# A change to a kernel

A Trainium2 kernel in raw Bass. Each change is traced through the code before it is run; then its result is given, and at the end why.

## The inputs

From the reference program:

~~~python
D_MODEL = 1024
BATCH = 1
SEQ = 512
DEPTH = 1
GRID_W = 64
CTX_LEN = 256
D_A = D_MODEL
HEAD_A = 64
H_A = D_A // HEAD_A
R_W = 64
R_A = 64
R_G = 128
SHIFT_W = 3
GN_EPS = 64e-5
D_B = D_MODEL
CHUNK = 128
G_B = 8
C_B = D_B // G_B
N_EXP = 16
CAP_FACTOR = 2
D_FF = 2 * D_MODEL
N_RWKV = 3 * D_A + 2 * R_W + 2 * R_A + R_G
N_IN = N_RWKV + 2 * D_B + 2 * D_MODEL
ALPHA = (2 * DEPTH) ** 0.25
BETA = (8 * DEPTH) ** -0.25
LN_EPS = 1e-5
_first_inputs = first_inputs
_narrow_inputs = first_inputs
DEPTH_2 = 2
N_EVEN = (DEPTH_2 + 1) // 2
N_ODD = DEPTH_2 // 2
EPS = 1e-6
DA_HEADS = 4
DA_HEAD_DIM = 64
DA_WIDTH = DA_HEADS * 2 * DA_HEAD_DIM
Q_BLOCK = 128
T5_BUCKETS = 32
T5_MAX_DIST = 128
LRU_WIDTH = D_MODEL // 2
LRU_BLOCKS = 8
LRU_BLOCK = LRU_WIDTH // LRU_BLOCKS
CONV_W = 4
CONV_PAD = (2, 1)
LRU_C = 8.0
EVEN_IN = 4 * DA_WIDTH + 2 * LRU_WIDTH
EVEN_MIX = DA_WIDTH + LRU_WIDTH
NA_HEADS = 16
NA_HEAD_DIM = 64
NA_WIDTH = NA_HEADS * NA_HEAD_DIM
NA_WIN_R = 8
NA_WIN_C = 16
def setup_inputs(seed=0):
    out = dict(first_inputs(seed))
    for name, value in second_inputs(seed + 1).items():
        if name != "x":
            out[name + "_2"] = value
    return out
def setup_inputs(seed=0):
    import zlib
    import numpy as np
    out = dict(_drawn_inputs(seed))
    spreads = {}
    factors = {'ada_b_2': 6.959,
     'norm_g_2': 8.0,
     'final_g_2': 8.519,
     't5_table_2': 8.0,
     'da_lam_2': 8.0,
     'da_subln_g_2': 8.0,
     'lru_conv_b_2': 8.0,
     'lru_w_a_2': 3.358,
     'lru_b_a_2': 47.69,
     'lru_b_x_2': 8.0,
     'na_rpb_2': 8.0}
    for name, (base, spread) in spreads.items():
        noise = np.random.default_rng([zlib.crc32(name.encode()), seed]).standard_normal(out[name].shape)
        drawn = base * np.exp(spread * noise) if base else spread * noise
        out[name] = __import__('jax').numpy.asarray(drawn.astype(out[name].dtype))
    for name, factor in factors.items():
        out[name] = (out[name] * factor).astype(out[name].dtype)
    return out
~~~

## The kernel

This version passes the check below. Parts that the changes do not touch are left out, as marked.

~~~python
from contextlib import ExitStack
import concourse.bass as bass
import numpy as np
from concourse import mybir
F32 = mybir.dt.float32
ALU = mybir.AluOpType
ACT = mybir.ActivationFunctionType
AX = mybir.AxisListType
P = 128
T, TC, D = 512, 256, 1024
TA = T + TC
KT = D // P
# ... lines 13 to 34 left out
        self.bank = [stack.enter_context(nc.psum_tensor(f"bank{i}", [P, 512], F32)) for i in range(8)]
# ... lines 36 to 51 left out
def start_at_one(nc, sems):
    with nc.Block() as block:
        @block.sync
        def _(sp):
            for sem in sems.values():
# ... lines 57 to 104 left out
class Conditioning:
# ... lines 106 to 110 left out
        self.row = k.sb(name + "_row", [P, 2, self.W], s)
# ... lines 112 to 139 left out
    def move_row(self, act, i):
# ... lines 141 to 143 left out
        act.activation(self.row[:, i % 2, :], self.k.bank[self.row_banks[i % 2]][:], ACT.Copy).then_inc(self.row_moved, 1)
    def add_bias(self, dve, chunks, at, bias):
        per = self.W // P
# ... lines 147 to 154 left out
        per = self.W // P
        self.out = bank[:, 0:per * len(chunks)]
        self.w = k.sb("ws_w", [P, 2, KT // 2, self.W], s)
        self.sums = k.sb("ws_sums", [P, self.SUMS, self.W], s)
# ... lines 159 to 192 left out
        per = self.W // P
# ... lines 194 to 200 left out
        per, which = self.W // P, self.chunks[chunks[0]][2]
# ... lines 202 to 205 left out
def stage_modulated_norm(k, hT, w_low, low_loaded, masks):
# ... lines 207 to 209 left out
    S = {n: k.sem("n1_" + n) for n in names}
    own_d, own_p = k.sem("n1_dve"), k.sem("n1_pool")
    with ExitStack() as s, nc.Block() as block:
# ... lines 213 to 222 left out
        sc = k.sb("sc", [P, KT, 3], s)
# ... lines 224 to 245 left out
        def _(act):
# ... lines 247 to 253 left out
            for j in range(KT):
                act.wait_ge(S["turned"], 2 * j + 2)
                act.wait_ge(S["scaled"], 1)
                act.activation(hT[:, j, T:TA], k.bank[2 + 2 * (j % 2)][:, 0:TC], ACT.Identity,
                               scale=sc[:, j, 1:2], bias=k.mod[:, j, 1:2]).then_inc(S["moved_c"], 1)
# ... lines 259 to 312 left out
    mm, shift_done = (k.sem("lr_" + x) for x in "mm shift_done".split())
# ... lines 314 to 347 left out
STEPS = TA // HEAD
CTX_STEPS = TC // HEAD
LEVELS = 5
MASK_COPIES = 5
def scan_masks(k, s):
    return dict(
        cum=k.sb("m_cum", [P, 2, 2, P], s),
        part=k.sb("m_part", [P, 2, 2, 2, HEAD], s),
# ... lines 356 to 378 left out
    def keep(view, base, pattern, mult, fill=0.0, op=ALU.is_ge):
# ... lines 380 to 385 left out
        for part in range(2):
# ... lines 387 to 403 left out
def copy_scan_masks(sp, m):
    lower, upper = slice(0, HEAD), slice(HEAD, P)
    sp.wait_ge(m["made"], 1)
    sp.dma_start(m["part"][upper], m["part"][lower]).then_inc(m["copied"], 16)
# ... lines 408 to 413 left out
class Scratch:
# ... lines 415 to 418 left out
    def take(self, pe, *what):
        n, R = len(self.nth), len(self.banks)
        self.nth[what] = n
        if n >= R:
            pe.wait_ge(self.moved[n % R], n // R)
        return self.banks[n % R]
    def fill(self, last, *what):
        last.then_inc(self.filled[self.nth[what] % len(self.banks)], 1)
# ... lines 427 to 432 left out
    def settled(self, eng, *what):
        n, R = self.nth[what], len(self.banks)
        eng.wait_ge(self.moved[n % R], n // R + 1)
def stage_scan(k, hT, th, da, sg, ya, spare, m, first_chunk, first_loaded):
    nc, A = k.nc, k.A
    bank = k.bank
# ... lines 439 to 442 left out
    S = {n: k.sem("scan_" + n) for n in names}
    own_d, own_p = k.sem("scan_dve"), k.sem("scan_pool")
    H = [slice(HEAD * h, HEAD * h + HEAD) for h in range(2)]
    O = H[::-1]
    XS, CS = slice(TC, TA), slice(0, TC)
    SEGMENTS = (CS, XS)
    GROUPS = STEPS // 4
    with ExitStack() as s:
# ... lines 451 to 464 left out
        bt = k.sb("bt", [P, 2, TA], s)
        kt = k.sb("kt", [P, 2, TA], s)
        sig = k.sb("sig", [P, 2, TA // P, P], s)
        qr = k.sb("qr", [P, 2, 2, 2, TA], s)
# ... lines 469 to 472 left out
        px = k.sb("px", [P, STEPS - CTX_STEPS, 2, 2, 2, HEAD], s)
        pc = k.sb("pc", [P, CTX_STEPS, 2, 2, HEAD], s)
        X = k.sb("X", [P, 2, 8, HEAD], s)
        XT = k.sb("XT", [P, GROUPS, 8, HEAD], s)
        pm = k.sb("pm", [P, 8, HEAD], s)
        tokK = k.sb("tokK", [P, STEPS, 2, HEAD], s)
        Z = k.sb("Z", [P, 2, 2, HEAD], s)
# ... lines 480 to 484 left out
        tokV = per_step(flat[:, 0:2 * TA])
        tokB = per_step(flat[:, 2 * TA:4 * TA])
        sqj = flat[:, 4 * TA:5 * TA]
        U = flat[:, 5 * TA:5 * TA + P].rearrange("p (d c) -> p d c", d=2)
        rn = flat[:, 5 * TA + P:5 * TA + 2 * P].rearrange("p (d c) -> p d c", d=2)
# ... lines 490 to 495 stand in the diff
        taps = A["shift_conv"][0, :, 0:3 * D].rearrange("w (s n c) -> n w s c", s=3, n=KT)
        vec = lambda name: A[name].rearrange("l (n c) -> n l c", c=P)
        r_k = A["r_k"][0].rearrange("(n h) c -> n (h c)", h=2)
# ... lines 499 to 503 left out
        live = lambda j: 0 <= j < KT
        cs = lambda n: slice(HEAD * n, HEAD * n + HEAD)
        TURNS = range(-1, KT + 1)
        level_no = lambda j, g, l: (j * GROUPS + g) * LEVELS + l + 1
        step_no = lambda j, n: j * STEPS + n + 1
        z_no = lambda j, n: j * (STEPS - 1) + n + 1
        z_scaled_no = lambda j, n: j * (STEPS - 2) + n
        y_no = lambda j, n: j * (STEPS - CTX_STEPS) + n - CTX_STEPS + 1
        K_X, K_V, R_X, V_X = range(4)
# ... lines 513 to 521 left out
        def part(n, d, l, i):
            if n < CTX_STEPS:
                return pc[:, n, d, l, :]
            return px[:, n - CTX_STEPS, d, l, i, :]
        @block.tensor
        def _(pe):
# ... lines 528 to 556 left out
            def project(j, which, piece):
                if not live(j):
                    return
                if piece == 0:
# ... lines 561 to 566 left out
                    if proj_no(j, which) > 1:
                        pe.wait_ge(S["shift"], shift_no(j, which - 1) if which else shift_no(j - 1, V_X))
# ... lines 569 to 588 left out
            def spread_inverse(j):
# ... lines 590 to 592 left out
                for i in range(2):
                    o = sc.take(pe, "inverse", j, i)
                    for t in range(4 * i, min(4 * i + 4, NT)):
                        last = mm(o[:, (t - 4 * i) * P:(t - 4 * i + 1) * P], sqj[:, t * P:t * P + P], k.ident[:], start=True, stop=True)
                    sc.fill(last, "inverse", j, i)
            def cumulate(j, t):
# ... lines 599 to 604 left out
                o = sc.take(pe, "cum", j, t)
                for d in range(2):
                    if t < NC_:
                        tile = NX + t if d == 0 else NT - 1 - t
                    else:
                        tile = t - NC_ if d == 0 else NT - 1 - t
# ... lines 611 to 639 stand in the diff
                elif name == "B":
                    pe.wait_ge(S["be_done"], 2 * j + (g > 0) + 1)
                else:
                    pe.wait_ge(S["ke_done"], 2 * j + (g > 0) + 1)
                return sc.take(pe, "tok" + name, j, g)
            def turn_tokens(o, name, g, q):
                n, d = 4 * g + q // 2, q % 2
                src = (vjr if d else vj)[:, cs(n)] if name == "V" else (bt if name == "B" else kt)[:, d, cs(n)]
                for h in H:
                    last = mm(o[h, cs(q)], src[h], m["id64"][h], start=True, stop=True)
# ... lines 650 to 657 left out
            def multiply(j, g, q):
                for h, c in zip(H, O):
                    last = mm(INV[c, cs(q)], part(4 * g + q // 2, q % 2, 0, 0)[h], X[h, (j * GROUPS + g) % 2, q, :], start=True, stop=True)
                return last
            def product_ready(j, g, l):
                if l == 0:
                    sc.settled(pe, "x0", j, g)
                if level_no(j, g, l) > 1:
                    pe.wait_ge(S["x_done"], level_no(j, g, l) - 1)
            def product(j, g, l, sj, before, n):
                inverse, values, keys = live(j), live(sj) and before is not None and before >= CTX_STEPS, n is not None and n < STEPS - 1 and live(sj)
                if inverse:
                    product_ready(j, g, l)
                if values:
                    values_ready(sj, before)
                for q in range(8):
                    if inverse:
# ... lines 675 to 696 stand in the diff
                if live(j):
                    pe.wait_ge(S["mask"], level_no(j, g, LEVELS - 1))
                if live(tj):
                    pe.wait_ge(S["xt0_done"], tj * GROUPS + tg + 1)
                    o = sc.take(pe, "x0", tj, tg)
                for q in range(8):
                    if live(j):
                        for c in O:
                            last = mm(INVT[c, q * HEAD // 2:(q + 1) * HEAD // 2], pm[c, q, :], XT[c, g, q, HEAD // 2:HEAD], start=True, stop=True)
                    if live(tj):
                        for h, c in zip(H, O):
                            turned = mm(o[h, cs(q)], XT[c, tg, q, :], m["id64"][c], start=True, stop=True)
                if live(j):
                    last.then_inc(S["corr"], 1)
                if live(tj):
                    sc.fill(turned, "x0", tj, tg)
            def correct(j, g, l):
                if not live(j):
                    return
                pe.wait_ge(S["mask"], level_no(j, g, l))
                b, w = 2 << l, HEAD // 2
                into = lambda bank, half, q: bank[half, q * w:q * w + w].rearrange("p (n i) -> p n i", i=b)
                for q in range(8):
                    for h, c in zip(H, O):
                        mm(into(INV, h, q), XT[c, g, q, :], blocks(pm[c, q, :], b, 0), start=True, stop=True)
# ... lines 722 to 751 stand in the diff
                pe.wait_ge(S["r_neg"], step_no(j, n))
                if n % 4 == 0:
# ... lines 754 to 760 stand in the diff
                    pe.wait_ge(S["z_done"], z_no(j, n) - 1)
                if n % 4 == 0:
                    sc.settled(pe, "tokK", j, n // 4)
                    sc.settled(pe, "tokV", j, n // 4)
            def carry(j, n, d):
                for h in H:
                    mm(DZ[h, cs(d)], tokK[h, n, d, :], tokV[h, n, d, :], start=(d == 0), stop=False, skip_group_check=True)
            def read_out(j, n):
# ... lines 769 to 773 left out
                if n < STEPS - 1:
                    for d in range(2):
                        for h in H:
                            last = mm(DZ[h, cs(d)], tokB[h, n, d, :], U[h, d, :], start=False, stop=True, skip_group_check=True)
# ... lines 778 to 781 left out
            def read_values(j, n, d, i):
                t = (STEPS - 1 - n) if d else n - CTX_STEPS
                left, right = ((Z[:, n % 2, d, :], qr[:, j % 2, 1, d, cs(n)]),
                               (tokV[:, n, d, :], part(n, d, 1, 1)),
                               (U[:, d, :], part(n, d, 0, 1)))[i]
                for h in H:
                    last = mm(Y[h, cs(t)], left[h], right[h], start=(n == CTX_STEPS and d == 0 and i == 0), stop=(i == 2), skip_group_check=True)
                return last
# ... lines 790 to 809 left out
            def spread_rstd(j):
                if not live(j):
                    return
                pe.wait_ge(S["rstd_wide"], j + 1)
                o = sc.take(pe, "rstd", j)
                for t in range(NX):
                    last = mm(o[:, t * P:t * P + P], ysq[:, t * P:t * P + P], k.ident[:], start=True, stop=True)
                sc.fill(last, "rstd", j)
            def gate(j):
                if live(j):
                    pe.wait_ge(S["g_loaded"], 16 * (j + 1))
                    o = sc.take(pe, "gate", j)
                    sc.fill(mm(o[:], g2j[:], sg[:], start=True, stop=True), "gate", j)
            def beside(j, at):
# ... lines 824 to 826 left out
                if at == (0, 0, 1):
                    project(b, K_X, 0)
                if at == (0, 1, 0):
                    project(b, K_X, 1)
# ... lines 831 to 844 stand in the diff
                    rates(b, 2)
                    to_tokens(j, "B", 0)
                if at == (0, 4, 0):
                    to_tokens(j, "K", 0)
                    decays(b, 0)
                if at == (0, 4, 1):
                    center(a)
                    decays(b, 1)
                    decays(b, 2)
# ... lines 854 to 872 stand in the diff
                if at == (1, 3, 1):
                    project(b, R_X, 1)
                if at == (1, 4, 1):
                    project(b, R_X, 2)
# ... lines 877 to 887 left out
                if at == (2, 2, 1):
                    scores(b, 0)
                    scores(b, 2)
# ... lines 891 to 900 left out
            BESIDE = {(0, 0): ("V", 0), (1, 0): ("V", 1), (1, 1): ("B", 1), (1, 2): ("K", 1), (1, 3): ("V", 2), (1, 4): ("B", 2),
                      (2, 0): ("K", 2)}
            for j in TURNS:
                for s in range(3):
                    sj, n = steps_of(j, s)
# ... lines 906 to 919 stand in the diff
                            solve(sj, n + l)
                            correct(j, s, l)
                            read_out(sj, n + l)
# ... lines 923 to 926 left out
        def _(sp):
# ... lines 928 to 954 left out
            for b in range(1, KT + 1):
# ... lines 956 to 965 left out
                if live(b):
                    sp.wait_ge(S["proj"], proj_no(b - 1, K_V))
# ... lines 968 to 977 left out
        def _(act):
            f = act.activation
            col = lambda j, c: pcol[:, j % 3, c:c + 1]
# ... lines 981 to 989 stand in the diff
                    f(U, RU[:, P:2 * P].rearrange("p (d v) -> p d v", d=2), ACT.Copy).then_inc(S["u_done"], 1)
            def rate(j, i):
                if not live(j):
                    return
                o = sc.read(act, "rate", j, i)
                if i == 0:
                    act.wait_ge(S["par_done"], j + 1)
                    if j:
                        act.wait_ge(S["be_done"], 2 * j)
                if i == 0:
                    last = f(ra[:, 0, XS], o[:], ACT.Sigmoid, bias=col(j, 14))
                elif i == 1:
# ... lines 1002 to 1040 left out
            def square(j):
                if live(j):
                    act.wait_ge(S["shift"], shift_no(j, K_V))
                    f(sqj, kj[:], ACT.Square, scale=col(j, 9)).then_inc(S["sq_done"], 1)
# ... lines 1045 to 1048 left out
            def widen(j):
                if live(j):
                    act.wait_ge(S["ss_inv"], j + 1)
                    f(sqj.rearrange("p (n c) -> p n c", c=HEAD), length[:].rearrange("p t h -> p (t h)").unsqueeze(2).to_broadcast([P, 2 * NT, HEAD]),
                      ACT.Copy).then_inc(S["inverse_wide"], 1)
            def blend(j):
                if live(j):
# ... lines 1056 to 1058 left out
                    f(kt[:], ra[:], ACT.Identity, scale=col(j, 10), bias=col(j, 16)).then_inc(S["t1_done"], 1)
# ... lines 1060 to 1069 left out
            def copy_y(j):
                if live(j):
                    act.wait_ge(S["y_mm"], y_no(j, STEPS - 1))
                    if j:
                        sc.settled(act, "gate", j - 1)
                    f(yj[:], Y[:], ACT.Copy).then_inc(S["y_copied"], 1)
# ... lines 1076 to 1088 left out
            def beside(j, at):
# ... lines 1090 to 1110 left out
                    deviation(a)
                if at == (1, 0, 1):
                    widen_rstd(a)
                if at == (1, 1, 0):
# ... lines 1115 to 1125 stand in the diff
                if at == (1, 4, 1):
                    x0(j, 2)
                    widen(b)
                if at == (2, 0, 0):
# ... lines 1130 to 1146 left out
            def widen_rstd(j):
                if live(j):
                    act.wait_ge(S["rstd_done"], j + 1)
                    f(ysq[:].rearrange("p (n c) -> p n c", c=HEAD), rstd[:].unsqueeze(2).to_broadcast([P, 2 * NX, HEAD]),
                      ACT.Copy).then_inc(S["rstd_wide"], 1)
            for j in TURNS:
                for s in range(3):
                    sj, n = steps_of(j, s)
# ... lines 1155 to 1162 left out
        def _(pool):
# ... lines 1164 to 1166 left out
            def xt0(j, g):
                if not live(j):
                    return
                pool.wait_ge(S["part_moved"], j * GROUPS + g + 1)
# ... lines 1171 to 1173 left out
                pool.wait_ge(own_p, j * GROUPS + g + 1)
                tt(o, o, wide(m["id64"][:]), ALU.add).then_inc(S["xt0_done"], 1)
            def new_k(j):
# ... lines 1177 to 1179 left out
                pool.wait_ge(S["shift"], shift_no(j, K_V))
                tt(kt[:, 0, :], kt[:, 0, :], kj[:], ALU.mult)
                tt(kt[:, 1, CS], kt[:, 1, CS], kj[:, CS][:, ::-1], ALU.mult)
                tt(kt[:, 1, XS], kt[:, 1, XS], kj[:, XS][:, ::-1], ALU.mult).then_inc(S["kf_done"], 1)
            def scaled_k(j, seg):
# ... lines 1185 to 1190 left out
                tt(kt[:, :, c], kt[:, :, c], bt[:, :, c], ALU.mult).then_inc(S["ke_done"], 1)
            def r_times_k(j):
                if not live(j):
                    return
                pool.wait_ge(S["rr_done"], j + 1)
                pool.wait_ge(S["ke_done"], 2 * j + 2)
# ... lines 1197 to 1201 left out
                tt(rkr[:, j % 2, :], qr[:, j % 2, 1, 0, XS], kt[:, 0, XS], ALU.mult).then_inc(S["rk_done"], 1)
            def reverse_v(j, seg):
                if not live(j):
                    return
                pool.wait_ge(S["shift"], shift_no(j, (K_V, V_X)[seg]))
# ... lines 1207 to 1221 left out
        def _(dve):
# ... lines 1223 to 1225 left out
            def mask(j, g, l):
                if live(j):
                    dve.wait_ge(S["prod"], level_no(j, g, l))
                    tt(pm[:], INV[:].rearrange("p (q t) -> p q t", q=8), m["level"][:, l, :].unsqueeze(1).to_broadcast([P, 8, HEAD]),
                       ALU.mult).then_inc(S["mask"], 1)
            def update(j, g, l):
                if not live(j):
                    return
                dve.wait_ge(S["corr"], level_no(j, g, l))
# ... lines 1235 to 1240 left out
                tt(x, x, z(INVT), ALU.subtract).then_inc(S["x_done"], 1)
            def state(j, n):
                if live(j) and n < STEPS - 1:
                    scale = lambda n: g2[:, j % 2, :, n:n + 1].to_broadcast([P, 2, HEAD])
                    new = Z[:, (n + 1) % 2]
                    dve.wait_ge(S["z_mm"], z_no(j, n))
                    if n == 0:
                        dve.wait_ge(S["g2_done"], j + 1)
                        tt(new, DZ.rearrange("p (d v) -> p d v", d=2), scale(n), ALU.mult).then_inc(S["z_done"], 1)
# ... lines 1250 to 1254 left out
                    if n + 1 < STEPS - 1:
                        dve.wait_ge(S["z_done"], z_no(j, n))
                        tt(ZG, new, scale(n + 1), ALU.mult).then_inc(S["z_scaled"], 1)
# ... lines 1258 to 1263 left out
            def shift(j, which):
                if not live(j):
                    return
                dve.wait_ge(S["proj"], proj_no(j, which))
                mine = Steps(dve, S["shift"], shift_no(j, which - 1) if which else SHIFTED * j)
                taps_of = lambda i: [col(j, 3 * t + i) for t in range(3)]
                if which == K_X:
                    if j:
                        dve.wait_ge(S["ke_done"], 2 * j)
                    shifted(mine, dve, [(kj[:, XS], PROJ[:], T)], taps_of(1))
                elif which == K_V:
                    if j:
                        sc.settled(dve, "tokV", j - 1, 0)
                    parts_ = ((kj[:, CS], PROJ[:, 0:TC], taps_of(1)), (vj[:, CS], PROJ[:, TC:2 * TC], taps_of(2)))
                    for dst, z, w in parts_:
                        mine.then(ts(dst, z, w[1], None, ALU.mult))
                    mine.settle()
                    for dst, z, w in parts_:
                        mine.then(stt(dst[:, 1:TC], z[:, 0:TC - 1], w[0], dst[:, 1:TC], ALU.mult, ALU.add))
                    mine.settle()
                    for dst, z, w in parts_:
                        mine.then(stt(dst[:, 0:TC - 1], z[:, 1:TC], w[2], dst[:, 0:TC - 1], ALU.mult, ALU.add))
                    mine.settle()
                elif which == R_X:
                    shifted(mine, dve, [(rj[:], PROJ[:], T)], taps_of(0))
                else:
                    if j:
                        sc.settled(dve, "tokV", j - 1, 1)
                        sc.settled(dve, "tokV", j - 1, 2)
                    shifted(mine, dve, [(vj[:, XS], PROJ[:], T)], taps_of(2))
# ... lines 1294 to 1297 left out
            def parts(j, n):
                if not live(j):
                    return
                z = sc.read(dve, "score", j, n)
                if n >= CTX_STEPS:
                    if j:
                        dve.wait_ge(S["y_mm"], y_no(j - 1, n))
                    last = tt(px[:, n - CTX_STEPS].rearrange("p d l i t -> p (d l i t)"), z[:],
                              m["part"][:].rearrange("p d l i t -> p (d l i t)"), ALU.mult)
                else:
                    if j:
                        dve.wait_ge(S["z_mm"], z_no(j - 1, n + 1))
                    for i in range(2):
                        last = tt(pc[:, n + i], z[:, 4 * HEAD * i:4 * HEAD * (i + 1)].rearrange("p (d l t) -> p d l t", d=2, l=2),
                                  m["part"][:, :, :, 0, :], ALU.mult)
                sc.free(last, "score", j, n)
# ... lines 1314 to 1337 left out
            def scaled_b(j, seg):
                if live(j):
                    dve.wait_ge(S["ke_done"], 2 * j + seg + 1)
                    c = SEGMENTS[seg]
                    tt(bt[:, :, c], bt[:, :, c], ra[:, :, c], ALU.mult).then_inc(S["be_done"], 1)
            def scaled_q(j, seg):
# ... lines 1344 to 1349 stand in the diff
                if not live(j):
                    return
                for t in range(NC_, NT):
                    sc.settled(dve, "cum", j, t)
                own.then(tt(qr[:, j % 2, 1, 0, XS], qr[:, j % 2, 1, 0, XS], rj[:], ALU.mult))
                by_step = lambda v: v.rearrange("p (n t) -> p n t", t=HEAD)
                tt(by_step(qr[:, j % 2, 1, 1, XS]), by_step(rj[:])[:, ::-1, :], by_step(qr[:, j % 2, 0, 1, XS])[:, :, ::-1],
                   ALU.mult).then_inc(S["rr_done"], 1)
            def decay_over_step(j):
                if live(j):
                    sc.settled(dve, "cum", j, NT - 1)
                    tt(g2[:, j % 2], eh[:, :, 0:STEPS - 1], eh[:, :, 1:STEPS], ALU.mult).then_inc(S["g2_done"], 1)
# ... lines 1362 to 1374 left out
            def gated(j):
                if live(j):
                    z = sc.read(dve, "gate", j)
                    dve.wait_ge(S["yn_done"], j + 1)
# ... lines 1379 to 1410 stand in the diff
                if at == (2, 0, 1):
                    unit_k(b)
                if at == (2, 1, 0):
                    shift(b, R_X)
                if at == (2, 1, 1):
                    rate_times_kk(b)
                if at == (2, 2, 0):
                    scaled_b(b, 0)
                    scaled_q(b, 0)
                if at == (2, 2, 1):
                    parts(b, 0)
                    parts(b, 2)
                if at == (2, 3, 0):
                    decay_over_step(b)
                if at == (2, 3, 1):
# ... lines 1426 to 1434 stand in the diff
                    for l in range(LEVELS):
                        mask(j, s, l)
                        beside(j, (s, l, 0))
                        update(j, s, l)
                        if l < 4:
                            state(sj, n + l)
# ... lines 1441 to 1443 left out
    bank = k.bank
# ... lines 1445 to 1456 left out
    at = {o[:2]: i for i, o in enumerate(outs)}
# ... lines 1458 to 1466 left out
    S = {n: k.sem("mg_" + n) for n in names}
# ... lines 1468 to 1477 left out
        row = k.sb("gt1_row", [P, D], s)
# ... lines 1479 to 1679 left out
def stage_route(k, x1, xn, aff, affinity, ring, w_in):
    nc, A, bank = k.nc, k.A, k.bank
    names = """w_in stats std sc2_made rows_mm rows_moved normed turned moved_a moved_d logits shifted e_done aff_done a_turned
        a_moved stored""".split()
    S = {n: k.sem("rt_" + n) for n in names}
    own_d = k.sem("rt_dve")
    with ExitStack() as s, nc.Block() as block:
# ... lines 1687 to 1703 left out
        def _(act):
            for i in range(4):
                act.wait_ge(S["rows_mm"], i + 1)
                act.activation(rows[:, i // 2, 512 * (i % 2):512 * (i % 2) + 512], bank[4 + i][:], ACT.Copy).then_inc(S["rows_moved"], 1)
            act.wait_ge(S["stats"], NX + 1)
            act.activation(rs[:], mv[:, :, 1], ACT.Sqrt, bias=eps[:, 0:1]).then_inc(S["std"], 1)
            for j in range(0, KT, 2):
                act.wait_ge(S["turned"], j + 1)
                act.activation(hT[:, j, :], bank[j][:], ACT.Copy).then_inc(S["moved_a"], 1)
# ... lines 1713 to 1773 left out
def stage_experts(k, x1, xn, aff, affinity, ring, w_in, hT, ev_w, ev_loaded):
    nc, A, bank = k.nc, k.A, k.bank
# ... lines 1776 to 1779 left out
    S = {n: k.sem("ex_" + n) for n in names}
# ... lines 1781 to 1783 left out
    with ExitStack() as s, nc.Block() as block:
# ... lines 1785 to 1789 left out
        part = k.sb("ex_part", [P, 3, NX, 2], s)
# ... lines 1791 to 1801 left out
        row = k.sb("gt2_row", [P, D], s)
# ... lines 1803 to 1943 left out
        def _(act):
            def gathered(q):
                for half in range(2):
                    act.wait_ge(S["gathered"], 2 * q + half + 1)
                    act.activation(xe[:, 4 * half:4 * half + 4, :].rearrange("p a c -> p (a c)"), bank[GATHER[half]][:],
                                   ACT.Copy).then_inc(S["gx_moved"], 1)
            def turned(q, f):
                act.wait_ge(S["hid_turned"], q * NF + f + 1)
                act.activation(hidT[:, 4 * f:4 * f + 4, :].rearrange("p a c -> p (a c)"), bank[TURN[f]][:],
                               ACT.Copy).then_inc(S["hidT_made"], 1)
            gathered(0)
            for q in range(PAIRS):
# ... lines 1956 to 1960 left out
                if q < PAIRS - 1:
                    act.wait_ge(S["gathered"], 2 * q + 3)
                    act.activation(xe[:, 0:4, :].rearrange("p a c -> p (a c)"), bank[GATHER[0]][:], ACT.Copy).then_inc(S["gx_moved"], 1)
                turned(q, 0)
                if q < PAIRS - 1:
                    act.wait_ge(S["gathered"], 2 * q + 4)
                    act.activation(xe[:, 4:8, :].rearrange("p a c -> p (a c)"), bank[GATHER[1]][:], ACT.Copy).then_inc(S["gx_moved"], 1)
# ... lines 1968 to 1972 left out
            def root_of_square(t):
# ... lines 1974 to 1976 left out
                act.activation(ss[:, t:t + 1], ss[:, t:t + 1], ACT.Sqrt, scale=1.0 / D, bias=eps[:, 1:2]).then_inc(S["root"], 1)
            def unit_rows(t):
                act.wait_ge(S["inverse"], t + 1)
                act.activation(xn[:, t, :], x1[:, t, :], ACT.Copy, scale=ss[:, t:t + 1]).then_inc(S["xn_made"], 1)
# ... lines 1981 to 1997 left out
        def _(dve):
# ... lines 1999 to 2009 left out
            def ranks(q):
# ... lines 2011 to 2025 left out
                dve.tensor_tensor(rank[:], part[:, 0], part[:, 2], ALU.add).then_inc(S["ranked"], 1)
# ... lines 2027 to 2115 left out
def stage_rms_mod(k, x, hT, layer, by_columns=False):
    nc, bank = k.nc, k.bank
    base = 48 + 24 * layer
    S = {n: k.sem(f"rms{layer}_" + n) for n in "eps_made square std normed turned moved_d moved_a gain_made".split()}
# ... lines 2120 to 2125 left out
    with ExitStack() as s, nc.Block() as block:
# ... lines 2127 to 2131 left out
        def _(act):
# ... lines 2133 to 2136 left out
            act.activation(ss[:], ss[:], ACT.Sqrt, scale=1.0 / D, bias=eps[:, 0:1]).then_inc(S["std"], 1)
# ... lines 2138 to 2169 left out
def stage_project_out(k, mixT, x, w_out, layer, ahead=()):
    nc, bank = k.nc, k.bank
    base = 48 + 24 * layer + 2 * KT
    S = {n: k.sem(f"po{layer}_" + n) for n in "w1_in diag_made row_mm row_moved made gated".split()}
# ... lines 2174 to 2176 left out
    with ExitStack() as s, nc.Block() as block:
        w = k.sb(f"po{layer}_w", [P, 2, KT, 512], s)
        diag = k.sb(f"po{layer}_diag", [P, KT, P], s)
        row = k.sb(f"po{layer}_row", [P, 2, 512], s)
        part = k.sb(f"po{layer}_part", [P, 2, 512], s)
# ... lines 2182 to 2209 left out
        def _(dve):
# ... lines 2211 to 2217 left out
            for i in range(2 * NX):
                h, n = i // NX, i % NX
                dve.wait_ge(S["made"], i + 1)
                dve.tensor_tensor(part[:, i % 2, :], bank[i % 6][:], row[:, h, :], ALU.mult).then_inc(S["gated"], 1)
# ... lines 2222 to 2224 left out
def stage_even_mixer(k, hT, mixT, w, w_loaded, retired):
    nc, A, bank = k.nc, k.A, k.bank
# ... lines 2227 to 2230 left out
    S = {n: k.sem("ev_" + n) for n in names}
# ... lines 2232 to 2238 left out
    with ExitStack() as s, nc.Block() as block:
# ... lines 2240 to 2327 left out
        def _(pe):
# ... lines 2329 to 2347 left out
            def score(j, n):
                if n == 0:
                    pe.wait_ge(S["qkv_moved"], 1 + j * 3 + 2)
                pe.wait_ge(S["scored"], 1 + j * 8 + 2 * n)
# ... lines 2352 to 2363 left out
            def values(j, n):
# ... lines 2365 to 2414 left out
        def _(act):
# ... lines 2416 to 2419 left out
            f(sp_t[:, 1, :], sp_t[:, 0, :], ACT.Exp, scale=-1.0).then_inc(S["small_in"], 1)
# ... lines 2421 to 2423 left out
            def move_xb(t):
                act.wait_ge(S["proj"], 1 + t * 6 + 1)
                act.wait_ge(S["conv_done"], 1 + t)
                f(xp[:, 2:2 + T], bank[0][:], ACT.Copy).then_inc(S["xb_moved"], 1)
# ... lines 2428 to 2433 left out
            def gates(j):
# ... lines 2435 to 2440 left out
                for d in range(2):
                    f(a[:, d, :], gate[:, d, :], ACT.Exp, scale=cols[:, 9 + d:10 + d]).then_inc(S["a_done"], 1)
                for d in range(2):
                    f(th[:, d, :], gate[:, d, :], ACT.Tanh, scale=cposj[:, d:d + 1]).then_inc(S["tanh_done"], 1)
# ... lines 2445 to 2449 left out
            def moved(j, n):
                act.wait_ge(S["attn_turned"], 1 + j * 4 + n + 1)
                act.wait_ge(S["pv"], 1 + j * 4 + max(n - 1, 0))
                f(attnT[:, n % 2, :], bank[4][:], ACT.Copy).then_inc(S["attnT_moved"], 1)
            def step(j, more):
# ... lines 2455 to 2478 left out
                f(ss[:], ss[:], ACT.Sqrt, scale=1.0 / P, bias=eps[:, 0:1]).then_inc(S["std"], 1)
# ... lines 2480 to 2486 left out
        def _(dve):
# ... lines 2488 to 2523 left out
            def score(own, j, n):
                view = bias[:, j, T - P - n * P:2 * T - P - n * P]
                for m in range(2):
                    dve.wait_ge(S["logits"], 1 + j * 8 + 2 * n + m + 1)
                    stt(l[:, n % 2, m, :], bank[2 + m][:], HEAD ** -0.5, view, ALU.mult, ALU.add).then_inc(S["scored"], 1)
                dve.wait_ge(S["scored"], 1 + j * 8 + 2 * n + 2)
# ... lines 2530 to 2593 left out
def stage_odd_mixer(k, hT, mixT, w, w_loaded):
    nc, A, bank = k.nc, k.A, k.bank
# ... lines 2596 to 2598 left out
    S = {n: k.sem("na_" + n) for n in names}
# ... lines 2600 to 2615 left out
    with ExitStack() as s, nc.Block() as block:
# ... lines 2617 to 2653 left out
        def _(pool):
# ... lines 2655 to 2678 left out
            with pool.Fori(1, PAIRS // 2) as i:
                for p in range(2):
                    pool.wait_ge(bias_in[p], i * 256 + 256)
                    pool.wait_ge(S["scored"], 1 + i * 16 + 8 * p - 8)
                    add_mask(p)
        @block.tensor
        def _(pe):
# ... lines 2686 to 2708 left out
            def score(j, p, n):
                if n == 0:
                    pe.wait_ge(S["qk_moved"], 1 + j * 2 + 2)
                pe.wait_ge(S["scored"], 1 + j * 8 + 2 * n)
# ... lines 2713 to 2715 left out
            def turn(j, n):
                for h in range(2):
                    pe.wait_ge(S["p_done"], 1 + j * 8 + 2 * n + h + 1)
                    pe.wait_ge(S["pT_moved"], 1 + j * 8 + 2 * max(n - 1, 0) + (h + 1 if n else 0))
                    for c, (at, size, _, half) in enumerate(CHUNKS[n]):
                        o, keys = bank[4 + h][rows_of(half), c * P:c * P + P], l[:, n % 2, h, at:at + size]
# ... lines 2722 to 2726 left out
            def values(j, p, n):
# ... lines 2728 to 2759 left out
        def _(act):
            f = act.activation
            def move_v(j, p):
                act.wait_ge(S["proj"], 1 + j * 4 + 3)
                f(v[:, p].rearrange("p n c -> p (n c)"), bank[2][:], ACT.Copy).then_inc(S["v_moved"], 1)
# ... lines 2765 to 2804 left out
        def _(dve):
# ... lines 2806 to 2819 left out
            def score(own, j, p, n):
                for h in range(2):
# ... lines 2822 to 2824 left out
                    stt(z, bank[h][:, 0:width(n)], HEAD ** -0.5, masked[:, p, h, FORM[n], 0:width(n)], ALU.mult, ALU.add).then_inc(S["scored"], 1)
                    dve.wait_ge(S["scored"], 1 + j * 8 + 2 * n + h + 1)
# ... lines 2827 to 2862 left out
def stage_final(k, x, out):
    nc, A = k.nc, k.A
    S = {n: k.sem("fin_" + n) for n in "g_in eps_made square std scaled done stored".split()}
    own_d = k.sem("fin_dve")
    with ExitStack() as s, nc.Block() as block:
# ... lines 2868 to 2879 left out
        def _(act):
# ... lines 2881 to 2884 left out
            act.activation(ss[:], ss[:], ACT.Sqrt, scale=1.0 / D, bias=eps[:, 0:1]).then_inc(S["std"], 1)
# ... lines 2886 to 2956 left out
~~~

## The check

Each version is built for the chip and then run in the instruction-level simulator with its race detector on. The run must end, and the outputs must be finite and agree with the reference within bounds. A version can fail by a data race, a semaphore race, a deadlock, NaN or inf, wrong values, a read of memory that it has not written, or a refusal by the build. The simulator fills memory that was never written with NaN and refuses most reads of bytes that still belong to an earlier tile. The race detector takes semaphore waits and drains, with what follows from them, as order. Queue order serves between TensorE's matmuls and transposes, except in the row-tile case below; on another engine it does not order a compute instruction's write after an earlier compute instruction's read, whatever the distance. It also counts as data races, when nothing orders them, two engines on one PSUM bank and 32-partition quadrant, reads included; two matmuls from different row tiles of one tiling mode into one bank and quadrant; and two Pool instructions in which different Q7 cores both read or both write the same 16 partitions, the cores being counted from each operand's start partition. A wait on an engine's compute instruction covers its earlier compute instructions. Most reads of SBUF or PSUM bytes last written under another tensor's name are refused, padding included.

## Change 1, to the kernel above

~~~diff
--- before.py
+++ after.py
@@ -490,6 +490,7 @@
         ZG = k.sb("ZG", [P, 2, HEAD], s)[:]
         Y, RU, INV, INVT, PROJ = (bank[i] for i in range(5))
         DZ = RU[:, 2 * P:3 * P]
+        RIGHT = INVT[:, 2 * P:3 * P]
         sc = Scratch(k, "scratch", bank[5:8])
         block = s.enter_context(nc.Block())
         w_rkv = A["w_in"][0, :, 0:3 * D].rearrange("(i p) (s n c) -> p i s n c", p=P, s=3, n=KT)
@@ -611,29 +612,27 @@
                     last = mm(o[:, 2 * P * d:2 * P * d + 2 * P], sig[:, d, tile, :], m["cum"][:, d].rearrange("p i t -> p (i t)"),
                               start=True, stop=True)
                 sc.fill(last, "cum", j, t)
+            def scores_ready(j, seg):
+                pe.wait_ge(S["ke_done"], 2 * j + seg + 1)
+                pe.wait_ge(S["be_done"], 2 * j + seg + 1)
+                pe.wait_ge(S["q_done"], 2 * j + seg + 1)
             def scores(j, n):
                 if not live(j):
                     return
-                seg = n >= CTX_STEPS
-                if n in (0, CTX_STEPS):
-                    pe.wait_ge(S["ke_done"], 2 * j + seg + 1)
-                    pe.wait_ge(S["be_done"], 2 * j + seg + 1)
-                    pe.wait_ge(S["q_done"], 2 * j + seg + 1)
-                o = sc.take(pe, "score", j, n)
-                if seg:
-                    z = o[:].rearrange("p (d l i t) -> p d l i t", d=2, l=2, i=2)
+                if n == 0:
+                    scores_ready(j, 0)
+                z = sc.take(pe, "score", j, n)[:].rearrange("p (n d l t) -> p n d l t", n=2, d=2, l=2)
+                for i in range(2):
                     for d in range(2):
                         for l, left in enumerate((bt, kt)):
                             for h in H:
-                                last = mm(z[h, d, l], left[h, d, cs(n)], qr[h, j % 2, :, d, cs(n)], start=True, stop=True)
-                else:
-                    z = o[:].rearrange("p (n d l t) -> p n d l t", n=2, d=2, l=2)
-                    for i in range(2):
-                        for d in range(2):
-                            for l, left in enumerate((bt, kt)):
-                                for h in H:
-                                    last = mm(z[h, i, d, l], left[h, d, cs(n + i)], qr[h, j % 2, 0, d, cs(n + i)], start=True, stop=True)
+                                last = mm(z[h, i, d, l], left[h, d, cs(n + i)], qr[h, j % 2, 0, d, cs(n + i)], start=True, stop=True)
                 sc.fill(last, "score", j, n)
+            def score_part(o, j, n, d, l):
+                z = o[:].rearrange("p (d l i t) -> p d l i t", d=2, l=2, i=2)
+                for h in H:
+                    last = mm(z[h, d, l], (bt, kt)[l][h, d, cs(n)], qr[h, j % 2, :, d, cs(n)], start=True, stop=True)
+                return last
             def take_tokens(j, name, g):
                 if name == "V":
                     pe.wait_ge(S["vr_done"], 2 * j + (g > 0) + 1)
@@ -675,22 +674,32 @@
                         last = multiply(j, g, q)
                         if q == 7:
                             last.then_inc(S["prod"], 1)
-                    if values and q < 6:
-                        y = read_values(sj, before, q // 3, q % 3)
+                    if values and q not in (5, 6):
+                        i = min(q, 5)
+                        y = read_values(sj, before, i // 3, i % 3)
+                        if i == 5:
+                            y.then_inc(S["y_mm"], 1)
+                    if keys and q in (5, 6):
                         if q == 5:
-                            y.then_inc(S["y_mm"], 1)
-                    if keys and q >= 6:
-                        if q == 6:
                             carry_ready(sj, n)
-                        carry(sj, n, q - 6)
-            def product_beside_tokens(j, g, l, name, group):
-                if not live(j):
+                        carry(sj, n, q - 5)
+            def product_beside_tokens(j, g, l, name, group, sj, n):
+                keys = n is not None and live(sj)
+                if not live(j):
+                    if keys:
+                        carry_ready(sj, n)
+                        for d in range(2):
+                            carry(sj, n, d)
                     return
                 product_ready(j, g, l)
                 o = take_tokens(j, name, group)
                 for q in range(8):
                     last = multiply(j, g, q)
                     turned = turn_tokens(o, name, group, q)
+                    if keys and q in (5, 6):
+                        if q == 5:
+                            carry_ready(sj, n)
+                        carry(sj, n, q - 5)
                 last.then_inc(S["prod"], 1)
                 sc.fill(turned, "tok" + name, j, group)
             def correct_last(j, g, tj, tg):
@@ -722,30 +731,47 @@
                     for c in O:
                         last = mm(into(INVT, c, q), pm[c, q, :], blocks(XT[c, g, q, :], b, 1), start=True, stop=True)
                 last.then_inc(S["corr"], 1)
-            def right_side(j, n):
-                if not live(j):
-                    return
+            def right_ready(j, n):
                 if n:
                     pe.wait_ge(S["u_done"], step_no(j, n - 1))
                 elif j:
                     pe.wait_ge(S["u_done"], step_no(j, 0) - 1)
+                if n == 8:
+                    pe.wait_ge(S["x_done"], level_no(j, GROUPS - 1, LEVELS - 1))
                 if n % 4 == 0:
                     sc.settled(pe, "tokV", j, n // 4)
-                if n < CTX_STEPS:
-                    sc.settled(pe, "score", j, n // 2 * 2)
-                else:
-                    sc.settled(pe, "score", j, n)
-                if n:
+                sc.settled(pe, "score", j, n // 2 * 2 if n < CTX_STEPS else n)
+            def right_part(j, n, i, d):
+                left, right = ((part(n, d, 1, 0), tokV[:, n, d, :]), (qr[:, j % 2, 0, d, cs(n)], Z[:, n % 2, d, :]))[i]
+                if i == 1 and d == 0:
                     pe.wait_ge(S["z_done"], z_no(j, n - 1))
-                alone = n == STEPS - 1
-                for d in range(2):
-                    for h in H:
-                        last = mm(RU[h, cs(d)], part(n, d, 1, 0)[h], tokV[h, n, d, :], start=(alone and d == 0), stop=(n == 0), skip_group_check=True)
-                if n:
+                for h, c in zip(H, O):
+                    last = mm(RIGHT[c, cs(d)], left[h], right[h], start=(i == d == 0), stop=(i == 1 or n == 0), skip_group_check=True)
+                return last
+            def right_side(j, n):
+                if not live(j):
+                    return
+                right_ready(j, n)
+                for i in range(2 if n else 1):
                     for d in range(2):
-                        for h in H:
-                            last = mm(RU[h, cs(d)], qr[h, j % 2, 0, d, cs(n)], Z[h, n % 2, d, :], start=False, stop=True, skip_group_check=True)
+                        last = right_part(j, n, i, d)
                 last.then_inc(S["r_mm"], 1)
+            def right_side_beside_scores(j, n, tj, tn):
+                if live(j):
+                    right_ready(j, n)
+                if live(tj):
+                    if tn == CTX_STEPS:
+                        scores_ready(tj, 1)
+                    o = sc.take(pe, "score", tj, tn)
+                for q in range(4):
+                    if live(j) and (n or q < 2):
+                        last = right_part(j, n, q // 2, q % 2)
+                        if q == (3 if n else 1):
+                            last.then_inc(S["r_mm"], 1)
+                    if live(tj):
+                        scored = score_part(o, tj, tn, q // 2, q % 2)
+                if live(tj):
+                    sc.fill(scored, "score", tj, tn)
             def solve(j, n):
                 if not live(j):
                     return
@@ -754,7 +780,7 @@
                     pe.wait_ge(S["x_done"], level_no(j, n // 4, LEVELS - 1))
                 for d in range(2):
                     for h, c in zip(H, O):
-                        last = mm(RU[h, cs(2 + d)], XT[c, n // 4, n % 4 * 2 + d, :], rn[c, d, :], start=False, stop=True, skip_group_check=True)
+                        last = mm(RU[h, cs(2 + d)], XT[c, n // 4, n % 4 * 2 + d, :], rn[c, d, :], start=(n == STEPS - 1 and d == 0), stop=True, skip_group_check=True)
                 last.then_inc(S["u_mm"], 1)
             def carry_ready(j, n):
                 if n or j:
@@ -831,14 +857,9 @@
                     bonus(j)
                 if at == (0, 1, 1):
                     project(b, K_X, 2)
-                if at == (0, 2, 0):
+                if at == (0, 2, 1):
                     project(b, K_X, 3)
-                    scores(j, 4)
-                if at == (0, 2, 1):
-                    scores(j, 5)
-                    scores(j, 6)
                 if at == (0, 3, 0):
-                    scores(j, 7)
                     rates(b, 0)
                 if at == (0, 3, 1):
                     rates(b, 1)
@@ -854,19 +875,15 @@
                     project(b, K_V, 0)
                 if at == (1, 0, 0):
                     variance(a)
+                if at == (1, 0, 1):
                     project(b, K_V, 1)
-                if at == (1, 0, 1):
+                if at == (1, 1, 0):
                     project(b, K_V, 2)
-                if at == (1, 1, 0):
+                    spread_rstd(a)
+                if at == (1, 1, 1):
                     project(b, K_V, 3)
-                    spread_rstd(a)
+                if at == (1, 2, 1):
                     gate(a)
-                if at == (1, 2, 0):
-                    scores(j, 8)
-                    scores(j, 9)
-                if at == (1, 2, 1):
-                    scores(j, 10)
-                    scores(j, 11)
                 if at == (1, 3, 0):
                     project(b, R_X, 0)
                     squares(b)
@@ -906,14 +923,12 @@
                     for l in range(LEVELS):
                         at_step = n + l if l < 4 else None
                         if (s, l) in BESIDE:
-                            product_beside_tokens(j, s, l, *BESIDE[s, l])
-                            if live(sj) and at_step is not None:
-                                carry_ready(sj, at_step)
-                                for d in range(2):
-                                    carry(sj, at_step, d)
+                            product_beside_tokens(j, s, l, *BESIDE[s, l], sj, at_step)
                         else:
                             product(j, s, l, sj, n + l - 1 if l else None, at_step)
-                        if l < 4:
+                        if l < 4 and s < 2:
+                            right_side_beside_scores(sj, n + l, j, 4 + 4 * s + l)
+                        elif l < 4:
                             right_side(sj, n + l)
                         beside(j, (s, l, 0))
                         if l < 4:
@@ -981,9 +996,7 @@
             def negate(j, n):
                 if live(j):
                     act.wait_ge(S["r_mm"], step_no(j, n))
-                    for h, c in zip(H, O):
-                        last = f(rn[c], RU[h, 0:P].rearrange("p (d v) -> p d v", d=2), ACT.Copy, scale=-1.0)
-                    last.then_inc(S["r_neg"], 1)
+                    f(rn, RIGHT.rearrange("p (d v) -> p d v", d=2), ACT.Copy, scale=-1.0).then_inc(S["r_neg"], 1)
             def solved(j, n):
                 if live(j):
                     act.wait_ge(S["u_mm"], step_no(j, n))
@@ -1115,11 +1128,12 @@
                     tokens(j, "B", 1)
                 if at == (1, 2, 0):
                     tokens(j, "K", 1)
+                if at == (1, 2, 1):
                     square(b)
                 if at == (1, 3, 0):
                     tokens(j, "V", 2)
+                if at == (1, 3, 1):
                     part_moved(j, 2)
-                if at == (1, 3, 1):
                     root(b)
                 if at == (1, 4, 0):
                     tokens(j, "B", 2)
@@ -1344,6 +1358,8 @@
                 if not live(j):
                     return
                 c = SEGMENTS[seg]
+                if seg:
+                    dve.wait_ge(S["rr_done"], j + 1)
                 tt(qr[:, j % 2, 0, 0, c], qr[:, j % 2, 0, 0, c], kkj[:, c], ALU.mult)
                 tt(qr[:, j % 2, 0, 1, c], qr[:, j % 2, 0, 1, c], kkj[:, c][:, ::-1], ALU.mult).then_inc(S["q_done"], 1)
             def scaled_r(j):
@@ -1379,32 +1395,22 @@
                     sc.free(stt(ya[:, j, :], yj[:], col(j, 13), z[:], ALU.add, ALU.mult), "gate", j)
             def beside(j, at):
                 a, b = j - 1, j + 1
+                if at[0] < 2 and at[1] < 4 and at[2] == 0:
+                    parts(j, 4 + 4 * at[0] + at[1])
                 if at == (0, 0, 0):
                     params(b)
-                if at == (0, 1, 0):
+                if at == (0, 1, 1):
                     bonus(j)
-                if at == (0, 2, 0):
-                    parts(j, 4)
-                if at == (0, 2, 1):
-                    parts(j, 5)
-                    parts(j, 6)
+                if at == (0, 3, 0):
                     shift(b, K_X)
-                if at == (0, 3, 0):
-                    parts(j, 7)
                 if at == (1, 0, 0):
                     inverse_deviation(a)
-                if at == (1, 1, 0):
+                if at == (1, 1, 1):
                     normed(a)
-                if at == (1, 1, 1):
+                if at == (1, 2, 0):
+                    shift(b, K_V)
+                if at == (1, 3, 0):
                     gated(a)
-                    shift(b, K_V)
-                if at == (1, 2, 0):
-                    parts(j, 8)
-                    parts(j, 9)
-                if at == (1, 2, 1):
-                    parts(j, 10)
-                    parts(j, 11)
-                if at == (1, 3, 0):
                     clamp(b)
                 if at == (1, 4, 0):
                     invert(b)
@@ -1426,9 +1432,9 @@
                     scaled_r(b)
                 if at == (2, 4, 0):
                     scaled_b(b, 1)
+                    scaled_q(b, 1)
                 if at == (2, 4, 1):
                     shift(b, V_X)
-                    scaled_q(b, 1)
             for j in TURNS:
                 for s in range(3):
                     sj, n = steps_of(j, s)
~~~

### Trace

1. Hunks in order.
- `RIGHT = INVT[:, 2 * P:3 * P]`: new name, bank 3, columns 256..383.
- `scores` keeps only context steps; `scores_ready` and `score_part` are new. They touch scratch banks 5..7 and read bt, kt and qr.
- `product`: values at q 0..4 and 7, carry at q 5, 6. `product_beside_tokens` takes over the carry (DZ, bank 1).
- `right_ready`, `right_part`, `right_side`, `right_side_beside_scores`: the target moves from RU to RIGHT, the output half from h to c, and the z_done wait moves.
- `solve`: start flag at n == 11.
- PE `beside`: the scores leave; projections, `spread_rstd` and `gate` shift.
- Main PE loop: scores 4..11 ride beside the right sides.
- ACT: `negate` is one instruction; `square` and `part_moved(j, 2)` move later.
- DVE: `scaled_q` seg 1 waits rr_done and moves to (2,4,0); `parts`, `bonus`, shifts, `normed` and `gated` are rescheduled.

2. Is the layout of RIGHT right? `mm(RIGHT[c, cs(d)], left[h], right[h], ...)` puts half h's result on the other half. Before, `rn[c]` took `RU[h]`. Now `f(rn, RIGHT..., scale=-1.0)` copies partition to partition, so rn[c] again holds half h. `solve` reads `rn[c, d, :]` against XT[c]. The values agree. Shapes are [128, 2, 64] on both sides, and an ACT read of PSUM is legal.

3. Does RIGHT overlap INVT data? `correct` writes q*32 to q*32+32, columns 0..255; `correct_last` writes `q * HEAD // 2`, also 0..255. RIGHT begins at 256. The bytes are disjoint, but bank and quadrants are shared.

4. Row tiles: INVT[c] is written from row tile c (`pm[c]`), while RIGHT[c] is written from row tile h. Queue order does not serve here.
- Right side, then correct: the loop has right, beside, solve, correct. `solve` waits `r_neg`, ACT's `negate` waits `r_mm`, and `r_mm` sits on the last right matmul. So `correct` of the same level follows completed right matmuls.
- Correct, then next right: `update` waits corr and increments x_done after its last INVT read. `product_ready` waits `level_no(j, g, l) - 1`, and the right side stands behind that product.
- `correct_last` at l = 4 follows the solve of l = 3; the next level 0 waits x_done.
- In turn KT no product is live, yet step 8 of KT-1 runs. The wait under `if n == 8`, on `level_no(j, GROUPS - 1, LEVELS - 1)`, covers the last `correct_last` and the DVE read behind it.

`steps_of` is left out; BESIDE and `product`'s `before` use imply (j-1, 8), (j, 0), (j, 4) for s = 0, 1, 2.

5. PSUM conflicts on bank 3 between engines. PE right against DVE's `z(INVT)` read: x_done, as above. ACT `negate` against PE `correct`: r_neg, as above. ACT `negate` against DVE `update`: update waits corr, which lies behind r_neg. Next right against the previous negate: `u_done` of n-1 lies behind u_mm and so r_neg; n = 0 with j > 0 waits `step_no(j, 0) - 1`. No pair is left open.

6. Accumulation bits in bank 3. The Trainium skill's PSUM page says a first_mm matmul clears the whole bank on the quadrants written. (i, d) = (0, 0) starts on each half; (0, 1) finds clear bits and overwrites; (1, 0) and (1, 1) add. No INVT matmul comes between, since only scratch-bank scores interleave. INVT matmuls are all single start groups, so clearing their bits costs nothing. At n = 0 only i = 0 runs, and `r_mm` comes at q == 1.

7. Bits in RU (bank 1). For n < 11 `carry` starts at d = 0 and clears the bank; solve's columns 128..255 then overwrite, and `read_out` adds to DZ. At n = 11 there is no carry, and `start=(n == STEPS - 1 and d == 0)` clears per half; d = 1 overwrites. That replaces the old `alone` start.

Row tiles: carry is row h, solve is row c into half h. Carry n is issued before the last right of n, so r_mm covers it, and solve waits r_neg. For n = 11, `read_out` of step 10 also precedes r_mm(11). The DVE read of DZ for step n-1 is ordered by `z_done`, waited at `i == 1 and d == 0`, ahead of r_mm and so of solve. Closed.

8. Can the inner `carry_ready` deadlock before `prod`? It needs z_done of the previous step; DVE runs `state` of level l before `mask` of level l+1, so it is not behind this prod. Token waits at n = 0, 4, 8 name groups taken turns or levels earlier: tokK 0 at (0,4,0), tokK 1 at (1,2), tokK 2 at (2,0). In `product_beside_tokens` at (2,0) the open fill is tokK 2, while step 4 needs tokK 1. No cycle. BESIDE has no step 11, so the missing `n < STEPS - 1` is harmless; (1,4) gives n None.

9. Values: q 0..4 gives i 0..4, q 7 gives i 5, and y_mm goes up once. Six parts, in the same order.

10. Scores early: score 4 at (0,0) needs ke, be and q at 2j+2. DVE does `scaled_b(b, 1)` and `scaled_q(b, 1)` at (2,4,0) one turn before. `scaled_q` writes qr[.., 0, 1, XS], which `scaled_r` reads; `dve.wait_ge(S["rr_done"], j + 1)` orders it, and scaled_r sits at (2,3,1), earlier. The scores complete (1,3) before tokB 2 and tokK 2, so later rewrites of bt and kt behind those stay covered where they wait on them; these writers are partly unprinted.

11. `parts(j, 4 + 4s + l)` waits `y_mm` of (j-1, n): n = 8 is read out at (0,1) and is needed at (1,0); n = 11 at (0,4), needed at (1,3). Met. part_moved(j, 2) now follows parts 11 at (1,3,0).

12. Scratch with three banks. s = 0, b live: tokV0, s4, par, s5, bonus, s6, s7, rate0. s6 waits par; s7 waits s5; rate0 waits bonus, drained at DVE (0,1,1). s = 1: tokK1, s10, gate, tokV2, s11, squares: s11 waits s10, drained at (1,2,0); squares waits gate, drained by `gated` at (1,3,0) before `clamp`. All available.

Is there a risk in s4 and s8, whose take comes before the right matmuls? The predecessor of s8 was taken in the last beside of the level before, that of s4 at (2,3,0) of the turn before; the ACT lines draining them are partly unprinted. A cycle would need a drain placed after `negate`; nothing printed shows one.

13. Rescheduled pairs. Project K_X 3 at (0,2,1), shift at (0,3,0). K_V 3 at (1,1,1), shift at (1,2,0), `square` at ACT (1,2,1), `squares` on PE at (1,3,0), R_X piece 0 at (1,3,0). `spread_rstd` at (1,1,0), `normed` at (1,1,1). `gate` at (1,2,1), `gated` at (1,3,0). Each producer precedes its consumer. The reload of g2j behind the later gate is left out.

14. Weighing: the riskiest new access is RIGHT written from row tile h beside INVT from row tile c in bank 3; the x_done wait in `product_ready`, the `n == 8` wait and `r_neg` in `solve` close it. What remains is scratch order in unprinted lines. The forecast is a pass.

Verdict before the run: it passes the check (chance of passing: 80 in 100).

### Result

The version passed the check. It also gave the right result on a Trainium2 chip.

## Why change 1 passed

A near version failed with a data race:

~~~text
PsumBankConflict: PSUM bank conflict (core 0): PE WRITE(bank3) and the earlier PE WRITE(bank3) both use PSUM bank 3, partitions 64-95, and nothing orders them: the earlier instruction is PE instruction #11299 and engine PE is only synchronized with PE instructions through #11282. PSUM collision: two Tensor Engine matmuls from different row tiles (stationary operands at SBUF partitions 64 and 0, tiling mode 64x64) write the same PSUM bank quadrant (partitions 64-127 and 64-127) without ordering. The PE array runs different row tiles of one tiling mode concurrently; on trn2 this is NRT error 1004 (PSUM_COLLISION) at 4 or more fp32 columns per matmul and silently wrong sums at 1-2 columns.
[cut]
~~~

From that version to this one:

~~~diff
--- before.py
+++ after.py
@@ -737,4 +737,6 @@
                 elif j:
                     pe.wait_ge(S["u_done"], step_no(j, 0) - 1)
+                if n == 8:
+                    pe.wait_ge(S["x_done"], level_no(j, GROUPS - 1, LEVELS - 1))
                 if n % 4 == 0:
                     sc.settled(pe, "tokV", j, n // 4)
~~~

The new `RIGHT = INVT[:, 2 * P:3 * P]` puts the right sides in bank 3 beside `INVT`. `correct_last` writes `INVT[c, ...]` from stationary `pm[c]`; `right_part` writes `RIGHT[c, cs(d)]` from stationary `left[h]`. These are the same output half from opposite row tiles. The deciding rule comes from the PSUM page and the message: such writes into one bank and quadrant need ordering, which queue order does not give.

While the next head pair is live, `product_ready` gives the order: at its level 0 it waits `level_no(j, g, l) - 1`. In turn `KT` the inverse products stop, yet step 8 of pair `KT - 1` still runs. There only `if n == 8` with `pe.wait_ge(S["x_done"], level_no(j, GROUPS - 1, LEVELS - 1))` stands between. For j = 7 it waits 120, the value the missing product would have waited for.

The near version differs only by that wait. Its message reports two PE writes to bank 3, with stationaries at partitions 64 and 0, both into 64-127. The pair is likely `correct_last`'s upper half and the first `right_part` matmul, which has h lower and c upper; the message does not name the lines. Within a level, `r_neg` in `solve` orders the right side before `correct`.

The trace in hindsight. Step 4 decided it: it found the turn `KT` gap and named the `n == 8` wait that the near version lacks. Steps 4, 8, 10, 12 and 13 leaned on left-out lines: `steps_of`, several `beside` entries, the writers of bt and kt, the ACT drains of the scratch banks and the reload of `g2j`. Step 12's doubt, a cycle over the takes of s4 and s8, is settled for this build by the run ending; step 10's and step 13's reloads gave no reported race. The chip gave the right result for this version; the near version on a chip is not run.

To carry over. When a matmul output moves into a PSUM bank that another row tile writes, look for the order in the draining turns too, where the instruction that carried the wait is skipped because its work is no longer live.
